# A change to a kernel

A Trainium2 kernel in Tile. Each change is traced through the code before it is run; then its result is given, and at the end why.

## The inputs

From the reference program:

~~~python
D_MODEL = 1024
BATCH = 1
SEQ = 128
DEPTH = 1
DEC_BATCH = 1
DEC_SEQ = 2048
PAST_LEN = 128
GRID_W = 64
MIX_WIDTH = D_MODEL
A_WIDTH = MIX_WIDTH // 2
B_WIDTH = MIX_WIDTH - A_WIDTH
HEAD_DIM = 64
A_HEADS = A_WIDTH // HEAD_DIM
DECAY_LORA = 64
ICLR_LORA = 64
IN_WIDTH = 4 * A_WIDTH + 4 * B_WIDTH
IN_SPLITS = tuple(int(s) for s in np.cumsum([A_WIDTH] * 4 + [B_WIDTH] * 3))
NORM_EPS = 1e-6
GN_EPS = 64e-5
kernel_name = "bidir_rwkv7_shortconv_hybrid_dit_step"
_drawn_inputs = setup_inputs
def setup_inputs(seed: int = 0) -> dict:
    key = jax.random.key(seed)
    ks = jax.random.split(key, 32)
    f32 = jnp.float32
    L = DEPTH
    def nrm(k, shape, s):
        return jax.random.normal(k, shape, f32) * s
    return {
        "x_prompt": nrm(ks[0], (BATCH, SEQ, D_MODEL), 1.0),
        "x_sample": nrm(ks[1], (DEC_BATCH, DEC_SEQ, D_MODEL), 1.0),
        "c": nrm(ks[2], (DEC_BATCH, D_MODEL), 1.0),
        "state_wkv": nrm(ks[3], (DEC_BATCH, DEPTH, 2, A_HEADS, HEAD_DIM, HEAD_DIM), 0.5),
        "c_ctx": nrm(ks[4], (D_MODEL,), 1.0),
        "w_ada": nrm(ks[5], (L, D_MODEL, 3 * D_MODEL), 0.5 * D_MODEL ** -0.5),
        "b_ada": nrm(ks[6], (L, 3 * D_MODEL), 0.02),
        "norm_g": 1.0 + nrm(ks[7], (L, D_MODEL), 0.02),
        "w_in": nrm(ks[8], (L, D_MODEL, IN_WIDTH), D_MODEL ** -0.5),
        "shift_mu": jax.random.uniform(ks[9], (L, 3, A_WIDTH), f32),
        "decay_w0": jax.random.uniform(ks[10], (L, 2, A_WIDTH), f32, -4.0, 1.0),
        "decay_down": nrm(ks[11], (L, 2, D_MODEL, DECAY_LORA), D_MODEL ** -0.5),
        "decay_up": nrm(ks[12], (L, 2, DECAY_LORA, A_WIDTH), 0.5 * DECAY_LORA ** -0.5),
        "iclr_bias": nrm(ks[13], (L, 2, A_WIDTH), 0.5),
        "iclr_down": nrm(ks[14], (L, 2, D_MODEL, ICLR_LORA), D_MODEL ** -0.5),
        "iclr_up": nrm(ks[15], (L, 2, ICLR_LORA, A_WIDTH), 0.5 * ICLR_LORA ** -0.5),
        "kk_scale": 0.85 + nrm(ks[16], (L, A_WIDTH), 0.05),
        "ka_scale": 1.0 + nrm(ks[17], (L, A_WIDTH), 0.05),
        "bonus_rk": nrm(ks[18], (L, A_WIDTH), 0.1),
        "gn_w": 1.0 + nrm(ks[19], (L, A_WIDTH), 0.02),
        "gn_b": nrm(ks[20], (L, A_WIDTH), 0.02),
        "conv_w": nrm(ks[21], (L, 3, B_WIDTH), 3.0 ** -0.5),
        "w_out": nrm(ks[22], (L, MIX_WIDTH, D_MODEL), MIX_WIDTH ** -0.5),
        "final_g": 1.0 + nrm(ks[23], (D_MODEL,), 0.02),
    }
def setup_inputs(seed=0):
    import zlib
    import numpy as np
    out = dict(_drawn_inputs(seed))
    spreads = {}
    factors = {'state_wkv': 8.0, 'gn_w': 8.0, 'gn_b': 8.0, 'final_g': 2.904}
    for name, (base, spread) in spreads.items():
        noise = np.random.default_rng([zlib.crc32(name.encode()), seed]).standard_normal(out[name].shape)
        drawn = base * np.exp(spread * noise) if base else spread * noise
        out[name] = __import__('jax').numpy.asarray(drawn.astype(out[name].dtype))
    for name, factor in factors.items():
        out[name] = (out[name] * factor).astype(out[name].dtype)
    return out
~~~

## The kernel

This version passes the check below. Parts that the changes do not touch are left out, as marked.

~~~python
import numpy as np
from contextlib import ExitStack
import concourse.bass as bass
from concourse import mybir
from concourse.masks import make_identity
F32 = mybir.dt.float32
F32R = mybir.dt.float32r
BF16 = mybir.dt.bfloat16
AF = mybir.ActivationFunctionType
ALU = mybir.AluOpType
PSUM = bass.MemoryType.PSUM
DRAM = bass.MemoryType.DRAM
NT = 2176
NCTX = 128
BLK = [(0, 384), (384, 384), (768, 384), (1152, 384), (1536, 384), (1920, 256)]
THIRD = [(0, 1), (2, 3), (4, 5)]
DEC = 0.6065306597126334
V_MU, V_W0, V_IB, V_KK, V_KA, V_RK, V_GW, V_GB, V_CW, V_NG, V_BSH, V_BSC, V_C, V_CC = (
    0, 12, 20, 28, 32, 36, 40, 44, 48, 60, 68, 76, 84, 92)
NV = 100
D_MU1, D_MUH, D_W0H, D_IBH, D_KA2, D_RKQ, D_GWH, D_GBH, D_CWH = 0, 12, 24, 32, 40, 44, 48, 52, 56
ND = 68
OPS = dict(al0=0, rh0=1, ka0=2, be0=3, be1=0, ka1=1, rh1=2, al1=3)
class Ctx:
    pass
class Pool:
    def __init__(self, K, name, side, bufs=1, space=None):
        kw = dict(space=space) if space else {}
        self.cm = K.tc.tile_pool(name=name, bufs=bufs, side=side, reuse_waits="tile", **kw)
        self.tile = self.cm.__enter__().tile
    def close(self):
        self.cm.__exit__(None, None, None)
def phase1(K):
    nc, tc, A, S = K.nc, K.tc, K.A, K.S
    V, G, P, T = nc.vector, nc.gpsimd, nc.scalar, nc.tensor
# ... lines 36 to 44 left out
    idt = cp.tile([128, 128], F32, name="idt")
    make_identity(nc, idt)
    vec = cp.tile([128, NV], F32, name="vec")
    nc.sync.dma_start(vec[:], A["vec"])
    ones = tp.tile([128, 128], F32, tag="pv", name="ones", bufs=1)
    nc.sync.dma_start(ones[:], A["cst"][:, 0:128])
    onr = cp.tile([128, 128], F32R, name="onr")
    V.tensor_copy(onr[:], ones[:])
    onf = cp.tile([128, 128], F32R, name="onf")
    V.tensor_scalar(onf[:], ones[:], 0.0, 1.0, ALU.mult, ALU.add)
    smask = ca.tile([128, 384], BF16, name="smask")
    eps = cp.tile([128, 1], F32, name="eps")
    V.memset(eps[:], 1e-6)
    nln2 = cp.tile([128, 1], F32, name="nln2")
    V.memset(nln2[:], -0.6931471805599453)
    dv = cp.tile([128, ND], F32, name="dv")
    def ts(o, i, s1, s2=None, o0=ALU.mult, o1=ALU.add, eng=V):
        if s2 is None:
            eng.tensor_scalar(o, i, s1, None, o0)
        else:
            eng.tensor_scalar(o, i, s1, s2, o0, o1)
# ... lines 66 to 73 left out
    def vcol(i):
        return vec[:, i:i + 1]
    def dcol(i):
        return dv[:, i:i + 1]
    def load_up():
        raw = ta_.tile([128, 2, 2, 512], F32, tag="x", name="upraw", bufs=1)
        for h in range(2):
            nc.sync.dma_start(raw[h * 64:h * 64 + 64], A["wup"].rearrange("n (d p) c -> p n d c", d=2))
        parts = ca.tile([128, 8, 512], F32R, tag="upx", name="ups")
        hi, lo = [parts[:, i:i + 4].rearrange("p (n d) c -> p n d c", d=2) for i in (0, 4)]
        for n in range(2):
            V.tensor_copy(hi[:, n], raw[:, n])
            V.tensor_tensor(lo[:, n], raw[:, n], hi[:, n].bitcast(F32), ALU.subtract)
            for d in range(2):
                up[n, d] = (hi[:, n, d], lo[:, n, d])
    kept = set()
    def load_w(cb):
        w = wp.tile([128, 2, 8, 128], F32R, tag="w", name=f"w{cb}_{K.u()}", bufs=4)
        if cb in kept:
            nc.sync.dma_start(w[:].bitcast(F32), S["wsp"][cb])
            return w
        raw = wp.tile([128, 8, 128], F32, tag="wr", name=f"wr{cb}_{K.u()}", bufs=2)
        nc.sync.dma_start(raw[:], A["win"][cb])
        P.copy(w[:, 0], raw[:])
        V.tensor_tensor(w[:, 1], raw[:], w[:, 0].bitcast(F32), ALU.subtract)
        nc.sync.dma_start(S["wsp"][cb], w[:].bitcast(F32))
        kept.add(cb)
        return w
    def run(gen):
        for _ in gen:
            pass
    def make_h(j, x):
        t0, n = BLK[j]
        xt, rt = x
        hh = (hr if j in (0, 3) else hl).tile([128, 2, 8, 384], F32R, tag="h", name=f"h{j}")
# ... lines 109 to 120 left out
    def dense(w, hh, n, nm):
        ps = pmm.tile([128, 384], F32, tag="mm", name=f"mm{nm}_{K.u()}")
        products(ps, w, hh, n, range(8))
        return ps
    def products(ps, w, hh, n, ks):
        for k in ks:
            T.matmul(ps[:, :n], w[:, 0, k], hh[:, 0, k, :n], start=k == 0, stop=False)
            T.matmul(ps[:, :n], w[:, 0, k], hh[:, 1, k, :n], start=False, stop=False)
            T.matmul(ps[:, :n], w[:, 1, k], hh[:, 0, k, :n], start=False, stop=k == 7)
    sc = cp.tile([128, 8, 2], F32, name="silu_c")
    th = tp.tile([128, 8, 2], F32, tag="silth", name="silth")
# ... lines 132 to 136 left out
    def load_x(j, pool=ta_, tag="x"):
        t0, n = BLK[j]
        xt = pool.tile([128, 8, 384], F32, tag=tag, name=f"x{j}")
        nc.sync.dma_start(xt[:, :, :n], A["xt"].rearrange("(k p) t -> p k t", p=128)[:, :, t0:t0 + n])
        return xt
    scp = cp.tile([128, 8, 32], F32, name="scp")
    G.memset(scp[:], 0.0)
    V.tensor_copy(scp[:, :, 0:2], sc[:])
    sel = cp.tile([128, 2], F32, name="sel")
    nc.sync.dma_start(sel[:], A["cst"][:, 512:514])
    def mod_rows(ps, wt, ks):
        for i, k in enumerate(ks):
            q = 32 * (k % 4)
            T.matmul(ps[q:q + 32, :], scp[:, k, :], wt[:, i, :], start=k < 4, stop=k >= 4)
    def parts_of(t_, n, nm, eng):
        hi = ta_.tile([128, 384], F32R, tag="hsh", name=f"hsh{nm}", bufs=1)
        lo = ta_.tile([128, 384], F32R, tag="vt", name=f"hsl{nm}", bufs=1)
        P.copy(hi[:, :n], t_[:, :n])
        eng.tensor_tensor(lo[:, :n], t_[:, :n], hi[:, :n].bitcast(F32), ALU.subtract)
        return hi, lo
    def part_sum(o, t_, n, nm, eng=G):
        hi, lo = parts_of(t_, n, nm, eng)
        ps = pax.tile([128, 384], F32, tag="ax", name=f"ps{nm}")
        T.matmul(ps[:, :n], o[:], hi[:, :n], start=True, stop=False)
        T.matmul(ps[:, :n], o[:], lo[:, :n], start=False, stop=True)
        return ps
    def norm(*a):
        run(norm_steps(*a))
        return xb[a[0]]
    def norm_steps(j, xt, eng=G):
        t0, n = BLK[j]
        acc = ta_.tile([128, 384], F32, tag="kk" if j == 1 else "nrm", name=f"ssq{j}", bufs=1)
        P.activation(acc[:, :n], xt[:, 0, :n], AF.Square)
        for k in range(1, 8):
            sq = ta_.tile([128, 384], F32, tag="t", name=f"sqx{j}_{k}", bufs=2)
# ... lines 172 to 175 left out
        ps = part_sum(onf, acc, n, f"q{j}", eng)
# ... lines 177 to 181 left out
    hsl = [hr.tile([128, 8, 512], F32, tag="h", name="wadas0")]
    hsl += [hl.tile([128, 12, 512], F32, tag="h", name=f"wadas{i}") for i in range(1, 3)]
# ... lines 184 to 187 left out
    def first_products(ws, ks):
        n = BLK[0][1]
        if ks[0] == 0:
            psf.extend(pmm.tile([128, 384], F32, tag="mm", name=f"mmf{i}_{K.u()}") for i in range(len(ws)))
        for ps, w in zip(psf[-len(ws):], ws):
            products(ps, w, hs[0], n, ks)
    psm = {}
    for i, b in enumerate((0, 2, 1, 3)):
        pr = pmm.tile([128, 512], F32, tag="mm", name=f"psrow{b}")
# ... lines 197 to 207 left out
        rows = tp.tile([128, 512], F32, tag="pv", name=f"modrow{b}", bufs=1)
        V.tensor_copy(rows[:], pr[:])
        hf = b % 2
        if hf not in psm:
            psm[hf] = pax.tile([128, 8, 2], F32, tag="ax", name=f"psmod{hf}")
        for cb in range(4):
            T.matmul(psm[hf][:, b // 2 * 4 + cb, :], rows[:, cb * 128:(cb + 1) * 128], sel[:], start=True, stop=True)
        if b >= 2:
            gs = cp.tile([128, 4, 2], F32, name=f"gs{hf}")
            sh = cp.tile([128, 4, 2], F32, name=f"sh{hf}")
# ... lines 218 to 233 left out
    NRAW = 2
    rawl = [cp.tile([128, 6, 66], F32, name=f"rawl{i}") for i in range(NRAW)]
    rawc = [cp.tile([128, 130], F32, name=f"rawc{i}") for i in range(1)]
    for t_ in rawl:
        G.memset(t_[:, :, 0:1], 0.0)
        G.memset(t_[:, :, 65:66], 0.0)
    for t_ in rawc:
        G.memset(t_[:, 0:1], 0.0)
        G.memset(t_[:, 129:130], 0.0)
    NPP = 1
    pp = [[ca.tile([128, 6, 65], F32, name=f"pp{d}_{i}") for i in range(NPP)] for d in range(2)]
    for d in range(2):
        for t_ in pp[d]:
            G.memset(t_[:, :, 64 * d:64 * d + 1], 1.0)
    carry = cp.tile([128, 2, 3, 64], F32, name="vcarry")
    cnt = dict(raw=0, rawc=0, pp=0)
    def rot(lst, key):
        i = cnt[key]
        cnt[key] = i + 1
        return lst[i % len(lst)]
    def lat_off(j):
        return 128 if j == 0 else 0
    def shifted(ps, j, mi, g, nm, bufs=2):
        t0, n = BLK[j]
        lo = lat_off(j)
        R = (n - lo) // 64
        rp = rot(rawl, "raw")
        P.copy(rp[:, :R, 1:65], ps[:, lo:n].rearrange("p (r c) -> p r c", c=64))
        q1 = tp.tile([128, 384], F32, tag="q1", name=f"q1{nm}_{K.u()}", bufs=2)
        P.activation(q1[:, :n], ps[:, :n], AF.Identity, scale=dcol(D_MU1 + mi * 4 + g))
        s = tp.tile([128, 384], F32, tag="sh", name=f"sh{nm}_{K.u()}", bufs=2)
# ... lines 265 to 269 left out
        o = ta_.tile([128, 384], F32, tag="or" if nm == "v" else f"o{nm}", name=f"o{nm}_{K.u()}", bufs=bufs)
        V.scalar_tensor_tensor(o[:, :n], s[:, :n], dcol(D_MUH + mi * 4 + g), q1[:, :n], ALU.mult, ALU.add)
        return o
    def spill(name, g, j, t_, nm):
        t0, n = BLK[j]
        dst = S[f"ops{name[2]}"][OPS[name]] if name in OPS else S[name]
        nc.sync.dma_start(dst[g * 128:(g + 1) * 128, t0:t0 + n], t_[:, :n])
    def mixA(g, j, ws, hh, lw, pre):
        t0, n = BLK[j]
        nch = n // 64
        tl = lambda tag, b=1: (tp if tag == "sg" else ta_).tile([128, 384], F32, tag=tag, name=f"{tag}_{g}_{j}_{K.u()}", bufs=b)
# ... lines 281 to 295 left out
        for d in range(2):
            cs = slice(g * 128, g * 128 + 128)
            def lup(which):
                ps = pmm.tile([128, 384], F32, tag="mm", name=f"up{which}_{K.u()}")
                hi, lo = up[which, d]
                x = lw[which * 2 + d]
                T.matmul(ps[:, :n], hi[:, cs], x[:, :n], start=True, stop=False)
                T.matmul(ps[:, :n], lo[:, cs], x[:, :n], start=False, stop=True)
                return ps
# ... lines 305 to 346 left out
    def gateA(g, j, ws, hh, bsum):
        t0, n = BLK[j]
        tl = lambda tag, b=1: (tp if tag == "sg" else ta_).tile([128, 384], F32, tag=tag, name=f"{tag}_{g}_{j}_{K.u()}", bufs=b)
        wv, wg = ws
        vS = shifted(dense(wv, hh, n, "v"), j, 2, g, "v", 1)
        psv = pax.tile([128, 3, 128], F32, tag="ax", name=f"psv{g}_{j}")
        for i in range(n // 128):
            T.transpose(psv[:, i, :], vS[:, i * 128:(i + 1) * 128], idt[:])
        vt = ta_.tile([128, 3, 128], F32, tag="vt", name=f"vt{g}_{j}", bufs=1)
# ... lines 356 to 360 left out
        mn = ta_.tile([128, 3, 2], F32, tag="vmean", name=f"vmean{g}_{j}", bufs=1)
# ... lines 362 to 374 left out
    def convB(g, j, ws, hh):
        t0, n = BLK[j]
        lo = lat_off(j)
        R = (n - lo) // 64
# ... lines 379 to 381 left out
        ct = tp.tile([128, 384], F32, tag="q1", name=f"ct{g}_{j}", bufs=2)
# ... lines 383 to 385 left out
        def taps(o, prev, mid, nxt):
            ts(o, mid, cw[1])
            if prev is not None:
                V.scalar_tensor_tensor(o, prev, cw[0], o, ALU.mult, ALU.add)
            if nxt is not None:
                V.scalar_tensor_tensor(o, nxt, cw[2], o, ALU.mult, ALU.add)
        o = tp.tile([128, 7, 64], F32, tag="ob", name=f"ob{g}_{j}", bufs=2)
# ... lines 393 to 403 left out
        pv = tp.tile([128, 8, 64], F32, tag="pv", name=f"pv{g}_{j}", bufs=1)
# ... lines 405 to 412 left out
        r1 = 1 + R
# ... lines 414 to 421 left out
    def gateB(g, j, ws, hh, conv):
# ... lines 423 to 425 left out
        R = (n - lo) // 64
# ... lines 427 to 429 left out
        sg = tp.tile([128, 384], F32, tag="sg", name=f"sgb{g}_{j}", bufs=2)
# ... lines 431 to 433 left out
        bsv = tp.tile([128, 7, 64], F32, tag="pv", name=f"bsv{g}_{j}", bufs=1)
        dst = S["mixT"][512 + g * 128:640 + g * 128]
# ... lines 436 to 449 left out
    def gate_rows():
        for b in range(2):
            pr = pmm.tile([128, 512], F32, tag="mm", name=f"psgr{b}")
            for k2 in range(4):
                wt = wp.tile([128, 2, 512], F32, tag="wr", name=f"wgate{b}{k2}", bufs=2)
# ... lines 455 to 457 left out
            rows = tp.tile([128, 512], F32, tag="pv", name=f"gaterow{b}", bufs=1)
# ... lines 459 to 461 left out
            pg = pmm.tile([2, 512], F32, tag="mm", name=f"psgate{b}")
            T.matmul(pg[:], sel[:], rows[:], start=True, stop=True)
            gr = tp.tile([2, 512], F32, tag="pv", name=f"gate{b}", bufs=1)
# ... lines 465 to 468 left out
    def lora_down(j, wd, wi, pre):
        n = BLK[j][1]
        nm = j % 2
        lw = [ta_.tile([128, 384], F32R, tag=f"lw{i}_{nm}", name=f"lw{i}_{j}") for i in range(4)]
        for which, (w, fn) in enumerate(((wd, AF.Tanh), (wi, AF.Copy))):
            ps = pre[which] if pre else dense(w, hs[j], n, f"l{which}")
            f = tp.tile([128, 384], F32, tag="q1", name=f"lf{which}_{j}", bufs=2)
# ... lines 476 to 482 left out
    def coming(j, j2):
        yield from norm_steps(j, load_x(j))
        yield from make_h(j, xb[j])
        yield from norm_steps(j2, load_x(j2))
    for t3, js in enumerate(THIRD):
        wd, wi = wlora if t3 == 0 else (load_w(32), load_w(33))
        lws, pre, conv, sums = {}, {}, {}, {}
        more = coming(*THIRD[t3 + 1]) if t3 < 2 else iter(())
        WA, WB = ((4, 0), (8, 12)), ((20, 24), (28, 16))
        early = gate_rows() if t3 == 0 else iter(())
        def prepare(j):
            if j not in hs:
                if t3 == 0:
                    pre[0] = psf[2:]
                    mraw = ta_.tile([128, 384], F32, tag="t", name="smaskraw", bufs=2)
                    nc.sync.dma_start(mraw[:], A["cst"][:, 128:512])
                    V.tensor_copy(smask[:], mraw[:])
                run(make_h(j, xb[j]))
            lws[j] = lora_down(j, wd, wi, psf[:2] if j == 0 else None)
# ... lines 502 to 528 left out
        def partB(g, j, h, wb):
            if h == 0:
                conv[g, j] = convB(g, j, wb, hs[j])
            else:
                gateB(g, j, wb, hs[j], conv.pop((g, j)))
# ... lines 534 to 552 left out
        for _ in early:
# ... lines 554 to 556 left out
def layout(I):
# ... lines 558 to 577 left out
    cst[:, 128:512] = (np.arange(384) % 64 != 0).astype(np.float32)
    return dict(x=x, xt=xt, win=win, wup=wup, wada=wada, vec=vec, cst=cst)
SCR = {}
for _d in range(2):
    SCR[f"ops{_d}"] = (4, 512, NT)
    SCR[f"pc{_d}"] = (512, 34)
SCR.update(vt=(NT, 512), sg=(512, NT), q=(512, NT), mixT=(1024, NT))
NST = 17
MORD = ("Ff", "GgD", "", "Q")
ON_DVE = ""
LA = 3
ORDER_END = ('LbbbL', 'UU', 'U', '', 'BBB', '', '', '', '')
ORDER = ('LbbbL', '', 'U', 'U', 'U', '', 'BBB', '', '')
def phase2(K):
    nc, tc, A, S = K.nc, K.tc, K.A, K.S
    V, G, P, T = nc.vector, nc.gpsimd, nc.scalar, nc.tensor
    D = nc.sync.dma_start
    MF, MG, ME = (0, 1), (0, 1), (2, 3)
    B = Ctx()
    O = Ctx()
    O.scaled = None
    def setup_first():
        O.r0 = Pool(K, "p2r0", "right")
        O.rI = Pool(K, "p2rI", "right")
        O.r1 = Pool(K, "p2r1", "right")
        O.pm = Pool(K, "p2m", "right", 2, PSUM)
        B.msk = O.r0.tile([128, 4, 128], F32, name="msk")
        B.mkg = O.r0.tile([128, 2, 128], F32, name="mkg")
        for i, j in enumerate((0, 2, 4, 5)):
            D(B.msk[:, i], A["msk"][:, j, 0:128])
        for i, j in enumerate((1, 3)):
            D(B.mkg[:, i], A["msk"][:, j, 64:192])
        B.I2 = O.r0.tile([128, 64], F32, name="I2")
        D(B.I2[:], A["i2"])
        B.idt = O.r0.tile([128, 128], F32, name="idt2")
        D(B.idt[:], A["idt"])
        B.hm = O.r0.tile([128, 2], F32, name="hm")
        D(B.hm[:], A["cst"][:, 514:516])
        B.slots = []
        for i in range(2):
            new_slot(O.r0)
        B.bd = ring(O.r1, 2, [128, 8, 128], "bd", zero)
        B.rr = ring(O.r1, 2, [128, 5, 8, 64], "rr", presetR)
    def new_slot(pool):
        i = len(B.slots)
        B.slots.append([tuple(pool.tile([128, 8, w], F32, tag=f"{n}{i}{d}", name=f"{n}{i}{d}", bufs=1) for n, w in (("F", 128), ("GA", 128), ("Q", 64))) for d in range(2)])
    def spare(i, name, dt):
        tags = ["F10", "GA10", "F11", "GA11", "F00", "F01", "GA00", "GA01"]
        if i >= 8:
            return O.rI.tile([128, 1024], dt, tag="ab", name=name, bufs=2)
        return O.r0.tile([128, 1024], dt, tag=tags[i], name=name, bufs=1)
    def setup_rest():
        O.l0 = Pool(K, "p2l0", "left")
        O.l1 = Pool(K, "p2l1", "left")
        O.p2 = Pool(K, "p2s", "left", 2, PSUM)
        O.pS = Pool(K, "p2S", "left", 4, PSUM)
        O.r2 = Pool(K, "p2r2", "right")
        new_slot(O.r2)
        cp = O.l0
        vec = cp.tile([128, 4], F32, name="vec2")
        D(vec[:], A["vec"][:, V_GW:V_GW + 4])
        B.gwh = cp.tile([128, 4], F32, name="gwh")
        V.tensor_scalar(B.gwh[:], vec[:], 0.5, None, ALU.mult)
        B.geps = cp.tile([128, 1], F32, name="geps")
        V.memset(B.geps[:], 64e-5)
        B.pc = cp.tile([64, 2, 8, 34], F32, name="pc")
        for d in range(2):
            D(B.pc[:, d], S[f"pc{d}"].rearrange("(e c) n -> c e n", c=64))
        lt = ring(O.l1, 2, [128, 2, 8, 128], "stl", lambda t_: presetS(vl(t_)))
        rt = ring(O.l1, 2, [128, 2, 2, 8, 64], "str", presetS)
        B.lt, B.rt = lambda: vl(lt()), rt
        B.bu = O.l1.tile([128, 16, 32], F32, name="bu")
        B.zb = O.l1.tile([128, 2, 8, 128], F32, name="zb")
        zero(B.zb)
    def ring(pool, n, shape, name, init=None):
        l = [pool.tile(shape, F32, name=f"{name}{i}") for i in range(n)]
        if init:
            for t_ in l:
                init(t_)
        st = [0]
        def get():
            st[0] += 1
            return l[(st[0] - 1) % n]
        return get
    def copy(k, dst, src, negate=False):
        if negate:
            if k in ON_DVE:
                V.tensor_scalar(dst, src, -1.0, None, ALU.mult)
            else:
                P.activation(dst, src, AF.Copy, scale=-1.0)
        else:
            (V.tensor_copy if k in ON_DVE else P.copy)(dst, src)
    def zero(t_):
        G.memset(t_[:], 0.0)
    i2b = lambda n: B.I2[:].unsqueeze(1).broadcast_to((128, n, 64))
    def presetR(t_):
        V.tensor_copy(t_[:, 2], i2b(8))
    def vl(t_):
        return t_[:].rearrange("p h u (b t) -> p b h u t", b=2)
    def presetS(t_):
        for hd in range(2):
            V.tensor_copy(t_[0:64, 0, hd], B.I2[0:64].unsqueeze(1).broadcast_to((64, 8, 64)))
    def tl(shape, tag, b, pool=None, dt=F32):
        return (pool or O.l0).tile(shape, dt, tag=tag, name=f"{tag}_{K.u()}", bufs=b)
    stages = []
    for p in range(4):
        for b in range(4):
            stages.append([(0, [(p, 2 + 8 * b + u) for u in range(8)], b), (1, [(p, 2 + 8 * (3 - b) + u) for u in range(8)], 3 - b)])
    stages.insert(15, [(d, [(u // 2, u % 2) for u in range(8)], None) for d in range(2)])
    def load(dst, d, k, units, part):
        a, b = part.start, part.stop
        p, c0 = units[0]
        n = len(units)
        src = S[f"ops{d}"][k]
        if p == units[-1][0]:
            D(dst[part], src[p * 128 + a:p * 128 + b, c0 * 64:(c0 + n) * 64].rearrange("p (u t) -> p u t", t=64))
        else:
            src = src[p * 128:(p + n // 2) * 128, 0:128].rearrange("(g p) t -> p g t", p=128)[part]
            for u in range(2):
                D(dst[part].rearrange("p (g u) t -> p u g t", u=2)[:, u], src[:, :, u * 64:u * 64 + 64])
    def load_v(dst, units):
        if units[0][0] == units[-1][0]:
            p, c0 = units[0]
            D(dst.rearrange("t u h v -> t u (h v)"), S["vt"][c0 * 64:(c0 + 8) * 64, p * 128:(p + 1) * 128].rearrange("(u t) c -> t u c", t=64))
        else:
            for u in range(2):
                D(dst.rearrange("t (g u) h v -> t u g (h v)", u=2)[:, u], S["vt"][u * 64:u * 64 + 64, :].rearrange("t (g c) -> t g c", g=4))
    H0, H1, FULL = slice(0, 64), slice(64, 128), slice(0, 128)
    def make_bd(t_, src):
        copy("b", t_[0:64, :, 64:128], src[0:64])
        copy("c", t_[64:128, :, 0:64], src[64:128])
    def load_stk(t_, g, k, us):
        units = g.units[us]
        p, c0 = units[0]
        src = S[f"ops{g.d}"][k]
        n = 4 if p == units[-1][0] else 2
        for i in range(4 // n):
            dst = t_[0:64, 1, :, us.start + n * i:us.start + n * (i + 1)]
            x = src[(p + i) * 128:(p + i + 1) * 128, c0 * 64:(c0 + n) * 64]
            if t_ is g.rt:
                D(dst.rearrange("c h u t -> c h (u t)"), x.rearrange("(h c) t -> c h t", h=2))
            else:
                for hd in range(2):
                    D(dst[:, hd], x[hd * 64:hd * 64 + 64].rearrange("c (u t) -> c u t", t=64))
    def half(g, n):
        h = n if g.d == 0 else 1 - n
        return slice(h * 4, h * 4 + 4)
    def partL(s):
        st = Ctx()
        st.g = []
        for gi, (d, units, blk) in enumerate(stages[s]):
            g = Ctx()
            st.g.append(g)
            g.d, g.units, g.blk = d, units, blk
            g.rr = B.rr()
            if blk is None:
                for i, k in ((0, 0), (1, 1), (3, 2), (4, 3)):
                    load(g.rr[:, i], d, k, units, FULL)
            else:
                p, c0 = units[0]
                src = S[f"ops{d}"][:, p * 128:(p + 1) * 128, c0 * 64:(c0 + 8) * 64]
                for i, k in ((0, 0), (3, 2)):
                    D(g.rr[:, i:i + 2].rearrange("p k u t -> p k (u t)"), src[k:k + 2].rearrange("k p t -> p k t"))
        return st
    def partM(s, st):
        at = S["at"][s]
        for gi, g in enumerate(st.g):
            d = g.d
            rr = g.rr
            pb, qb = B.bd(), B.bd()
            make_bd(pb, rr[:, 0])
            make_bd(qb, rr[:, 4])
            g.F, g.GA, q = B.slots[s % LA][gi]
            g.Q = q[:].rearrange("p (k u) t -> p k (u t)", u=2)
            def transposes():
                pq = O.pm.tile([128, 4, 128], F32, tag="m", name=f"psQ{s}_{gi}")
                for k in range(4):
                    T.transpose(pq[:, k, :], rr[:, 4, 2 * k:2 * k + 2, :].rearrange("p u t -> p (u t)"), B.idt[:])
                copy("q", g.Q, pq[:])
            def product(h, dst, w, x, mask, nm):
                ps = O.pm.tile([128, 4, 128], F32, tag="m", name=f"ps{nm}{s}_{gi}_{h}")
                for i in range(4):
                    u = h * 4 + i
                    T.matmul(ps[:, i, :].rearrange("p (a b) -> p a b", b=64), w[:, u, :], x[:, :, u, :], start=True, stop=True)
                V.tensor_tensor(dst[:, h * 4:h * 4 + 4, :], ps[:], mask.unsqueeze(1).broadcast_to((128, 4, 128)), ALU.mult)
            def blocks():
                dg = tl([128, 8, 32], "dg", 1, O.rI)
                P.activation(dg[:], g.GA[:, :, 64:96], AF.Identity, scale=B.hm[:, 0:1])
                V.scalar_tensor_tensor(dg[:], g.GA[:, :, 96:128], B.hm[:, 1:2], dg[:], ALU.mult, ALU.add)
                nc.scalar.dma_start(at[gi * 8:gi * 8 + 8].rearrange("u s b j i -> (s b j) u i"), dg[:])
            F = lambda h: product(h, g.F, pb, rr[:, 2:4], B.msk[:, MF[d]], "F")
            GA = lambda h: product(h, g.GA, qb, rr[:, 1::-1], B.mkg[:, MG[d]], "G")
            ops = dict(Q=transposes, F=lambda: F(0), f=lambda: F(1), G=lambda: GA(0), g=lambda: GA(1), D=blocks)
            for piece in MORD:
                for c in piece:
                    ops[c]()
                yield
    def partI(s, st):
        at = S["at"][s]
        ab = tl([128, 32, 32], "ab", 2, O.rI)
        for h in range(2):
            D(ab[h * 64:h * 64 + 64].rearrange("p j i -> p (j i)"), at.rearrange("u s b j i -> (u s b) (j i)"))
        zt = tl([128, 16, 32], "zt", 2, O.rI)
        zf = zt[:].rearrange("p a b -> p (a b)")
        tmp = tl([128, 512], "ztmp", 1, O.rI)
        dg = tl([128, 16], "dgp", 1, O.rI)
        G.memset(zt[:], 0.0)
        for h in range(2):
            G.memset(zf[h * 64:(h + 1) * 64, h:512:34], 1.0)
        G.tensor_copy(dg[:], ab[:].rearrange("p j i -> p (j i)")[:, 1:1024:66])
        G.tensor_scalar(zf[0:64, 1:512:34], dg[0:64], -1.0, None, ALU.mult)
        tv = tmp[:].rearrange("p (j m) -> p j m", m=16)
        G.tensor_tensor(tv, ab[:, :, 0:32:2], dg[:].unsqueeze(1).broadcast_to((128, 32, 16)), ALU.mult)
        G.tensor_tensor(ab[:, :, 1:32:2], ab[:, :, 1:32:2], tv, ALU.subtract)
        for m in range(15):
            j, kn, n = 2 * m, m + 1, 30 - 2 * m
            tv = tmp[:, :kn * 2 * n].rearrange("p (q r i) -> p q r i", r=2, i=n)
            G.tensor_tensor(tv, ab[:, j:j + 2, j + 2:32].unsqueeze(1).broadcast_to((128, kn, 2, n)),
                            zt[:, :kn, j:j + 2].unsqueeze(3).broadcast_to((128, kn, 2, n)), ALU.mult)
            for r in range(2):
                G.tensor_tensor(zt[:, :kn, j + 2:32], zt[:, :kn, j + 2:32], tv[:, :, r], ALU.subtract)
        G.dma_start(S["zt"][s].rearrange("h u s b q i -> (h u s b) (q i)"), zf)
    def first_states(g):
        for u, (p, c) in enumerate(g.units):
            if g.blk is None and c == g.d:
                G.memset(g.sv[0:64, u], 0.0)
            elif g.blk is not None and c == (2 if g.d == 0 else 33):
                D(g.sv[0:64, u], S["sti"][:, g.d, 2 * p:2 * p + 2, :])
    def center_states():
        x = O.rI.tile([64, 16, 64], F32, tag="ab", name="st0", bufs=2)
        D(x[:], A["st0"].rearrange("k d h v -> k (d h) v"))
        mn = O.rI.tile([64, 16], F32, tag="dgp", name="st0mean", bufs=1)
        V.tensor_reduce(mn[:], x[:], mybir.AxisListType.X, ALU.add)
        V.tensor_scalar(mn[:], mn[:], -1.0 / 64, None, ALU.mult)
        V.tensor_tensor(x[:], x[:], mn[:].unsqueeze(2).broadcast_to((64, 16, 64)), ALU.add)
        D(S["sti"].rearrange("k d h v -> k (d h) v"), x[:])
    def partW(s, st):
        for g in st.g:
            g.lt, g.rt = B.lt(), B.rt()
            g.fs, g.gs = (g.lt, g.rt) if g.d == 0 else (g.rt, g.lt)
            g.E = []
        for n in range(2):
            for g in st.g:
                us = half(g, n)
                load_stk(g.fs, g, 2, us)
                load_stk(g.gs, g, 1, us)
                for i in range(2):
                    r = slice(64 - i * 64, 128 - i * 64)
                    copy("g", g.gs[64:128, 1, i, us], g.GA[r, us, 0:64])
                    k = us.start // 2
                    copy("h", g.gs[64:128, 0, :, us.start + i:us.stop:2], g.Q[i * 64:i * 64 + 64, k:k + 2].rearrange("p k (h c) -> p h k c", h=2))
                if n == 0:
                    g.sv = tl([128, 8, 2, 64], "sv", 4)
                    load_v(g.sv[64:128], g.units)
                    first_states(g)
            if n == 0:
                st.zc = tl([128, 16, 32], "zc", 1, O.l1)
                for h in range(2):
                    D(st.zc[h:128:2], S["zt"][s][h].rearrange("u s b q i -> (s b q) u i"))
            yield
    def partU(s, st):
        st.zr = tl([128, 16, 32], "zr", 1, O.l1)
        r = V.transpose(st.zr[:].rearrange("p u i -> p (u i)"), st.zc[:].rearrange("p u i -> p (u i)"))
        if O.scaled is not None:
            tc.add_manual_dep(r.ins, O.scaled.name, mybir.DependencyInfo(mybir.DependencyClass.NoSync, mybir.DependencyReason.DATA), reason="order")
        yield
        pu = O.p2.tile([128, 16, 32], F32, tag="s", name=f"psU{s}")
        rows = [(slice(sl * 64, sl * 64 + 32), slice(sl * 64 + 32, sl * 64 + 64)) for sl in range(2)]
        for u in range(16):
            for r0, r1 in rows:
                T.matmul(pu[r1, u, :], st.g[u // 8].GA[r0, u % 8, 96:128], st.zr[r0, u, :], start=True, stop=True)
        for r0, r1 in rows:
            copy("u", B.bu[r1], pu[r1])
        yield
        pw = O.p2.tile([128, 16, 32], F32, tag="s", name=f"psW{s}")
        for u in range(16):
            for r0, r1 in rows:
                T.matmul(pw[r0, u, :], B.bu[r1, u, :], st.zc[r1, u, :], start=True, stop=True)
        zf = B.zb[:].rearrange("p d u c -> p (d u) c")
        for r0, r1 in rows:
            for r in (r0, r1):
                copy("z", zf[r, :, r], st.zc[r])
            copy("n", zf[r0, :, r1], pw[r0], True)
# ... lines 861 to 864 left out
    def partB(s, st):
        for n in range(2):
            for gi, g in enumerate(st.g):
                us = half(g, n)
                g.E.append(tl([128, 4, 2, 128], "E", 4))
                px = O.p2.tile([128, 4, 128], F32, tag="s", name=f"psX{s}_{gi}_{n}")
                for i in range(4):
                    T.matmul(px[:, i, :], B.zb[:, gi, us.start + i, :], g.F[:, us.start + i, :], start=True, stop=True)
                for hd in range(2):
                    copy("x" if hd else "y", g.fs[64:128, :, hd, us], px[64 - hd * 64:128 - hd * 64].rearrange("p u (b t) -> p b u t", b=2), True)
            yield
            for h2 in range(2):
                for gi, g in enumerate(st.g):
                    us = half(g, n)
                    k = (h2 if g.d == 0 else 1 - h2) * 2
                    pe = O.p2.tile([128, 2, 2, 128], F32, tag="s", name=f"psE{s}_{gi}_{n}{h2}")
                    for i in range(2):
                        for hd in range(2):
                            T.matmul(pe[:, i, hd, :].rearrange("p (b t) -> p b t", b=2), g.lt[:, :, hd, us.start + k + i].rearrange("p b t -> p (b t)"), g.rt[:, :, hd, us.start + k + i], start=True, stop=True)
                    V.tensor_tensor(g.E[n][:, k:k + 2].rearrange("p a b c -> p (a b) c"), pe[:].rearrange("p a b c -> p (a b) c"),
                                    B.msk[:, ME[g.d]].unsqueeze(1).broadcast_to((128, 4, 128)), ALU.mult)
                yield
    def partS(s, st, nxt):
        sp = {}
        for i in range(8):
            for gi, g in enumerate(st.g):
# ... lines 891 to 901 left out
                if i % 4 == 0:
                    sp[gi] = O.pS.tile([128, 4, 2, 64], F32, tag="S", name=f"psS{s}_{gi}_{i}")
# ... lines 904 to 930 left out
        src = ps[64:128].rearrange("p q h v -> p q (h v)")
# ... lines 932 to 939 left out
    def finish(p, blk, y):
# ... lines 941 to 944 left out
        else:
            parts = [(p, slice(0, 512))]
        def fetch(nm, t_):
            if blk is None:
                D(t_[:].rearrange("p (g t) -> p g t", t=128), S[nm][:, 0:128].rearrange("(g p) t -> p g t", p=128))
            else:
                D(t_[:], S[nm][p * 128:(p + 1) * 128, t0:t0 + 512])
# ... lines 952 to 970 left out
        pt = O.p2.tile([128, 512], F32, tag="s", name=f"psT{K.u()}")
# ... lines 972 to 990 left out
    def first(s):
        sts[s] = partL(s)
        yield from partM(s, sts[s])
        partI(s, sts[s])
    def early():
        setup_first()
        center_states()
        for s in range(2):
            yield from first(s)
    def main():
        setup_rest()
        run = lambda gen: [None for _ in gen]
        W = partW(0, sts[0])
# ... lines 1004 to 1009 left out
        for _ in range(3):
            next(bb)
        tail = iter(())
        for s in range(NST):
            st = sts.pop(s)
            more = s + 1 < NST
            W = partW(s + 1, sts[s + 1]) if more else iter(())
# ... lines 1017 to 1019 left out
            def emit(k):
                for c in (ORDER if s < NST - 2 else ORDER_END)[k]:
                    next(gens[c], None)
# ... lines 1023 to 1069 left out
    one = np.ones((64, 64), np.float32)
    m = np.ones((128, 6, 192), np.float32)
    row, col = r[:, None], r[None, :]
# ... lines 1073 to 1079 left out
    return dict(st0=st0, msk=m, i2=i2, idt=np.eye(128, dtype=np.float32))
SCR2 = dict(at=(NST, 16, 2, 2, 32, 32), zt=(NST, 2, 16, 2, 2, 16, 32), nst=(64, 2, 8, 64), sti=(64, 2, 8, 64))
def phase3(K):
    nc, tc, A, S = K.nc, K.tc, K.A, K.S
    V, G, P, T = nc.vector, nc.gpsimd, nc.scalar, nc.tensor
    D = nc.sync.dma_start
    O = Ctx()
    wk = {}
    CONV, ATT = (4, 5, 6, 7), (0, 1, 2, 3)
    TILES = [5, 6, 7, 8, 9, 10, 11, 12, 0, 13, 14, 15, 16, 1, 2, 3, 4]
    AHEAD = TILES[:3]
    z0 = {}
    def load_k(k, hi, lo, eng):
        raw = O.r.tile([128, 1024], F32, tag="raw", name=f"woraw{k}", bufs=2)
        D(raw[:], A["wout"][k * 128:(k + 1) * 128, :])
        P.copy(hi[:], raw[:])
        eng.tensor_tensor(lo[:], raw[:], hi[:].bitcast(F32), ALU.subtract)
        wk[k] = (hi, lo)
    def load_m(pool, i, ks, b):
        t0 = i * 128
        a = "c" if ks is CONV else "a"
        mx = O.r.tile([128, 4, 128], F32, tag="raw", name=f"mx{a}{i}", bufs=2)
        D(mx[:], S["mixT"].rearrange("(k p) t -> p k t", p=128)[:, ks[0]:ks[0] + 4, t0:t0 + 128])
        mh = pool.tile([128, 4, 128], F32R, tag=f"mh{a}", name=f"mh{a}{i}", bufs=b)
        ml = pool.tile([128, 4, 128], F32R, tag=f"ml{a}", name=f"ml{a}{i}", bufs=b)
        P.copy(mh[:], mx[:])
        V.tensor_tensor(ml[:], mx[:], mh[:].bitcast(F32), ALU.subtract)
        return mh, ml
    def products(ps, ms, cs, ks, start, stop):
        mh, ml = ms
        for n, k in enumerate(ks):
            hi, lo = wk[k]
            T.matmul(ps[:], mh[:, n], hi[:, cs], start=start and n == 0, stop=False)
            T.matmul(ps[:], mh[:, n], lo[:, cs], start=False, stop=False)
            T.matmul(ps[:], ml[:, n], hi[:, cs], start=False, stop=stop and n == 3)
    HALF = [slice(0, 512), slice(512, 1024)]
    def weights():
        O.r = Pool(K, "p3r", "right")
        O.pr = Pool(K, "p3pr", "right", 2, PSUM)
        O.pu = O.pr
        for k in CONV:
            load_k(k, *[O.r.tile([128, 1024], F32R, name=f"wo{a}{k}") for a in "hl"], V)
        z0[AHEAD[0]] = O.r.tile([128, 1024], F32, name="z0_0")
    def ahead():
        for i in AHEAD:
            ms = load_m(O.r, i, CONV, 1)
            if i not in z0:
                z0[i] = K.spare(5 + len(z0), f"z0_{i}", F32)
            for h in range(2):
                ps = O.pr.tile([128, 512], F32, tag="u", name=f"psa{i}_{h}")
                products(ps, ms, HALF[h], CONV, True, True)
                P.copy(z0[i][:, HALF[h]], ps[:])
                yield
    def tail():
        O.l = Pool(K, "p3l", "left")
        for k in ATT:
            load_k(k, *[K.spare((8, 9, 4, 5, 0, 1, 2, 3)[k * 2 + n], f"wo{a}{k}", F32R) for n, a in enumerate("hl")], G)
        gb = O.l.tile([128, 2, 1024], F32, name="gb")
        for s in range(2):
            D(gb[:, s], S["gate"][s:s + 1, :].broadcast_to((128, 1024)))
        fg = O.l.tile([128, 1024], F32, name="fg")
        D(fg[:], A["fg"].broadcast_to((128, 1024)))
        eps = O.l.tile([128, 1], F32, name="eps3")
        V.memset(eps[:], 1e-6)
        yield
        def tl(shape, tag, i, dt=F32, b=2):
            return O.l.tile(shape, dt, tag=tag, name=f"{tag}{i}", bufs=b)
        for i in TILES:
# ... lines 1148 to 1158 left out
            for n, cs in enumerate(HALF):
                ps = O.pu.tile([128, 512], F32, tag="u", name=f"psu{i}_{cs.start}")
# ... lines 1161 to 1177 left out
    def rest(gen):
        O.pl = Pool(K, "p3pl", "left", 6, PSUM)
        O.pu = O.pl
        for _ in gen:
            pass
        for p in (O.pl, O.pr, O.l, O.r):
            p.close()
    K.weights, K.ahead, K.tail, K.rest = weights, ahead, tail, rest
def layout3(I):
    f = lambda n: np.asarray(I[n], np.float32)
    return dict(wout=np.ascontiguousarray(f("w_out")[0]), bgate=np.ascontiguousarray(f("b_ada")[:, 2048:]),
                fg=np.ascontiguousarray(f("final_g")[None]))
def build(nc, tc, A, outs):
    K = Ctx()
    K.nc, K.tc, K.A = nc, tc, A
    n = [0]
    def u():
        n[0] += 1
        return n[0]
# ... lines 1197 to 1206 left out
def kernel(**inputs):
# ... lines 1208 to 1210 left out
    L = {**layout(inputs), **layout2(inputs), **layout3(inputs)}
    nc = _bacc.Bacc("TRN2", target_bir_lowering=False, num_devices=1)
    arrays = {f"in_{k}": v for k, v in L.items()}
    A = {k: nc.dram_tensor(f"in_{k}", v.shape, F32, kind="ExternalInput").ap() for k, v in L.items()}
    outs = {"y": nc.dram_tensor("out_y", (NT, 1024), F32, kind="ExternalOutput").ap(),
            "nst": nc.dram_tensor("out_nst", (64, 2, 8, 64), F32, kind="ExternalOutput").ap()}
# ... lines 1217 to 1222 left out
~~~

## The check

Each version is built for the chip and then run in the instruction-level simulator with its race detector on. The run must end, and the outputs must be finite and agree with the reference within bounds. A version can fail by a data race, a semaphore race, a deadlock, NaN or inf, wrong values, a read of memory that it has not written, or a refusal by the build. The simulator fills memory that was never written with NaN and refuses most reads of bytes that still belong to an earlier tile. Tile gives a tile its slot at its first write; tiles of one tag take their slots in the order in which the code first writes them, while other ready work may be reordered; a deadlock over slots is found when the kernel is built.

## Change 1, to the kernel above

~~~diff
--- before.py
+++ after.py
@@ -583,9 +583,10 @@
     SCR[f"pc{_d}"] = (512, 34)
 SCR.update(vt=(NT, 512), sg=(512, NT), q=(512, NT), mixT=(1024, NT))
 NST = 17
-MORD = ("Ff", "GgD", "", "Q")
+MORD = ("F", "GD", "", "Q")
 ON_DVE = ""
 LA = 3
+NRR = 2
 ORDER_END = ('LbbbL', 'UU', 'U', '', 'BBB', '', '', '', '')
 ORDER = ('LbbbL', '', 'U', 'U', 'U', '', 'BBB', '', '')
 def phase2(K):
@@ -616,8 +617,7 @@
         B.slots = []
         for i in range(2):
             new_slot(O.r0)
-        B.bd = ring(O.r1, 2, [128, 8, 128], "bd", zero)
-        B.rr = ring(O.r1, 2, [128, 5, 8, 64], "rr", presetR)
+        B.rr = ring(O.r1, NRR, [128, 5, 8, 64], "rr", presetR)
     def new_slot(pool):
         i = len(B.slots)
         B.slots.append([tuple(pool.tile([128, 8, w], F32, tag=f"{n}{i}{d}", name=f"{n}{i}{d}", bufs=1) for n, w in (("F", 128), ("GA", 128), ("Q", 64))) for d in range(2)])
@@ -647,7 +647,7 @@
         rt = ring(O.l1, 2, [128, 2, 2, 8, 64], "str", presetS)
         B.lt, B.rt = lambda: vl(lt()), rt
         B.bu = O.l1.tile([128, 16, 32], F32, name="bu")
-        B.zb = O.l1.tile([128, 2, 8, 128], F32, name="zb")
+        B.zb = O.l1.tile([128, 2, 8, 64], F32, name="zb")
         zero(B.zb)
     def ring(pool, n, shape, name, init=None):
         l = [pool.tile(shape, F32, name=f"{name}{i}") for i in range(n)]
@@ -703,9 +703,10 @@
             for u in range(2):
                 D(dst.rearrange("t (g u) h v -> t u g (h v)", u=2)[:, u], S["vt"][u * 64:u * 64 + 64, :].rearrange("t (g c) -> t g c", g=4))
     H0, H1, FULL = slice(0, 64), slice(64, 128), slice(0, 128)
-    def make_bd(t_, src):
-        copy("b", t_[0:64, :, 64:128], src[0:64])
-        copy("c", t_[64:128, :, 0:64], src[64:128])
+    def rows64(i):
+        return slice(i * 64, i * 64 + 64)
+    def place(u, hd):
+        return hd if u < 4 else 1 - hd
     def load_stk(t_, g, k, us):
         units = g.units[us]
         p, c0 = units[0]
@@ -744,9 +745,6 @@
         for gi, g in enumerate(st.g):
             d = g.d
             rr = g.rr
-            pb, qb = B.bd(), B.bd()
-            make_bd(pb, rr[:, 0])
-            make_bd(qb, rr[:, 4])
             g.F, g.GA, q = B.slots[s % LA][gi]
             g.Q = q[:].rearrange("p (k u) t -> p k (u t)", u=2)
             def transposes():
@@ -754,20 +752,22 @@
                 for k in range(4):
                     T.transpose(pq[:, k, :], rr[:, 4, 2 * k:2 * k + 2, :].rearrange("p u t -> p (u t)"), B.idt[:])
                 copy("q", g.Q, pq[:])
-            def product(h, dst, w, x, mask, nm):
-                ps = O.pm.tile([128, 4, 128], F32, tag="m", name=f"ps{nm}{s}_{gi}_{h}")
+            def product(dst, w, x, mask, nm):
+                ps = [O.pm.tile([128, 4, 128], F32, tag="m", name=f"ps{nm}{s}_{gi}_{m}") for m in range(2)]
                 for i in range(4):
-                    u = h * 4 + i
-                    T.matmul(ps[:, i, :].rearrange("p (a b) -> p a b", b=64), w[:, u, :], x[:, :, u, :], start=True, stop=True)
-                V.tensor_tensor(dst[:, h * 4:h * 4 + 4, :], ps[:], mask.unsqueeze(1).broadcast_to((128, 4, 128)), ALU.mult)
+                    for m in range(2):
+                        for hd in range(2):
+                            u, r = m * 4 + i, rows64(hd)
+                            T.matmul(ps[m][rows64(place(u, hd)), i, :].rearrange("p (a b) -> p a b", b=64), w[r, u, :], x[r, :, u, :], start=True, stop=True)
+                for m in range(2):
+                    V.tensor_tensor(dst[:, m * 4:m * 4 + 4, :], ps[m][:], mask.unsqueeze(1).broadcast_to((128, 4, 128)), ALU.mult)
             def blocks():
                 dg = tl([128, 8, 32], "dg", 1, O.rI)
                 P.activation(dg[:], g.GA[:, :, 64:96], AF.Identity, scale=B.hm[:, 0:1])
                 V.scalar_tensor_tensor(dg[:], g.GA[:, :, 96:128], B.hm[:, 1:2], dg[:], ALU.mult, ALU.add)
                 nc.scalar.dma_start(at[gi * 8:gi * 8 + 8].rearrange("u s b j i -> (s b j) u i"), dg[:])
-            F = lambda h: product(h, g.F, pb, rr[:, 2:4], B.msk[:, MF[d]], "F")
-            GA = lambda h: product(h, g.GA, qb, rr[:, 1::-1], B.mkg[:, MG[d]], "G")
-            ops = dict(Q=transposes, F=lambda: F(0), f=lambda: F(1), G=lambda: GA(0), g=lambda: GA(1), D=blocks)
+            ops = dict(Q=transposes, F=lambda: product(g.F, rr[:, 0], rr[:, 2:4], B.msk[:, MF[d]], "F"),
+                       G=lambda: product(g.GA, rr[:, 4], rr[:, 1::-1], B.mkg[:, MG[d]], "G"), D=blocks)
             for piece in MORD:
                 for c in piece:
                     ops[c]()
@@ -822,8 +822,7 @@
                 load_stk(g.fs, g, 2, us)
                 load_stk(g.gs, g, 1, us)
                 for i in range(2):
-                    r = slice(64 - i * 64, 128 - i * 64)
-                    copy("g", g.gs[64:128, 1, i, us], g.GA[r, us, 0:64])
+                    copy("g", g.gs[64:128, 1, i, us], g.GA[rows64(place(us.start, i)), us, 0:64])
                     k = us.start // 2
                     copy("h", g.gs[64:128, 0, :, us.start + i:us.stop:2], g.Q[i * 64:i * 64 + 64, k:k + 2].rearrange("p k (h c) -> p h k c", h=2))
                 if n == 0:
@@ -855,23 +854,29 @@
                 T.matmul(pw[r0, u, :], B.bu[r1, u, :], st.zc[r1, u, :], start=True, stop=True)
         zf = B.zb[:].rearrange("p d u c -> p (d u) c")
         for r0, r1 in rows:
-            for r in (r0, r1):
-                copy("z", zf[r, :, r], st.zc[r])
-            copy("n", zf[r0, :, r1], pw[r0], True)
+            for r, c in ((r0, slice(0, 32)), (r1, slice(32, 64))):
+                copy("z", zf[r, :, c], st.zc[r])
+            copy("n", zf[r0, :, 32:64], pw[r0], True)
         yield
     ynew = {}
     held = {}
     pend = []
     def partB(s, st):
         for n in range(2):
+            px = []
+            for gi, g in enumerate(st.g):
+                g.E.append(tl([128, 4, 2, 128], "E", 4))
+                px.append(O.p2.tile([128, 4, 128], F32, tag="s", name=f"psX{s}_{gi}_{n}"))
+            for i in range(4):
+                for gi, g in enumerate(st.g):
+                    u = half(g, n).start + i
+                    for r in range(2):
+                        T.matmul(px[gi][rows64(r if gi == 0 else 1 - r), i, :], B.zb[rows64(r), gi, u, :], g.F[rows64(r), u, :], start=True, stop=True)
             for gi, g in enumerate(st.g):
                 us = half(g, n)
-                g.E.append(tl([128, 4, 2, 128], "E", 4))
-                px = O.p2.tile([128, 4, 128], F32, tag="s", name=f"psX{s}_{gi}_{n}")
-                for i in range(4):
-                    T.matmul(px[:, i, :], B.zb[:, gi, us.start + i, :], g.F[:, us.start + i, :], start=True, stop=True)
                 for hd in range(2):
-                    copy("x" if hd else "y", g.fs[64:128, :, hd, us], px[64 - hd * 64:128 - hd * 64].rearrange("p u (b t) -> p b u t", b=2), True)
+                    r = place(us.start, hd)
+                    copy("x" if hd else "y", g.fs[64:128, :, hd, us], px[gi][rows64(r if gi == 0 else 1 - r)].rearrange("p u (b t) -> p b u t", b=2), True)
             yield
             for h2 in range(2):
                 for gi, g in enumerate(st.g):
~~~

### Trace

1. Hunks in order.
- `MORD` drops "f", "g"; `NRR = 2` is new.
- `setup_first`: ring `bd` removed; `rr` ring sized by `NRR`, still 2.
- `B.zb` shrinks to [128,2,8,64].
- `make_bd` replaced by `rows64`, `place`.
- `partM`: `pb`, `qb` and their copies removed.
- `product`: two tag "m" PSUM tiles (pool `p2m`, bufs 2), 64-row matmuls, two mask multiplies; `ops` rebuilt on `rr[:, 0]`, `rr[:, 4]`.
- `partW`: copy "g" reads GA rows by `place`.
- `partU`: `zf` columns become 0:32 and 32:64.
- `partB`: both `px` (tag "s", pool `p2s`, bufs 2) live together, 64-row matmuls, new copy rows.

2. Constants. `MORD` still has four pieces, so `partM` yields 4 times per group, 8 per stage, as before. The letters F, G, D, Q all exist in the new `ops`. `partB` yields 1+2 per `n`, 6 in total, unchanged. The driver `main` is partly left out, and it sees the same counts.

3. Removed block. The `bd` ring takes with it its GpSimd zeroing, the ScalarE copies "b" and "c", and TensorE's waits on those copies. TensorE now reads `rr[:, 0]` and `rr[:, 4]` directly. `partL` writes slots 0,1 and 3,4 by DMA (`for i, k in ((0, 0), (3, 2))`, two slots each), and `presetR` writes slot 2. Every slot read has a writer on the same tile, which Tile tracks. Two SBUF tiles of 4096 B per partition are freed, and `zb` falls from 8192 to 4096 B, so space only shrinks.

4. Values of `product`. Old layout: `t_[0:64, :, 64:128] = src[0:64]`, so head 0 (contraction rows 0:64) landed on output rows 64:128 and head 1 on rows 0:64, for every unit. New layout: head `hd` lands at `rows64(place(u, hd))`, rows hd for u<4 and rows 1−hd for u≥4. Shapes: `w[r, u, :]` is [64,64], `x[r, :, u, :]` is [64,2,64], the output [64,2,64]. Starts are 0 or 64, legal tile positions. Does the mask depend on the half? The multiply applies `mask` over all 128 rows, so units 0–3 now meet the other half of `msk`/`mkg`. The lines of `layout2` that fill `m` are left out; this stays open and is not guessed.

5. Slots of tag "m". `ps[0]` is first written at i=0, m=0 and `ps[1]` at i=0, m=1: two live tiles, two slots. The next `product` waits for the previous multiplies, which depend only on earlier work, and `pq` takes one slot afterwards. No cycle forms. Each tile is 4·128·4 = 2048 B, exactly one bank.

6. Issue order in `product`, from `for i … for m … for hd`:
- i=0, m=0, u=0, hd=0: array rows 0:64, bank of `ps[0]`, partitions 0:64, columns 0:128.
- i=0, m=0, hd=1: rows 64:128, same bank, partitions 64:128.
- i=0, m=1, u=4, hd=0: rows 0:64, bank of `ps[1]`, partitions 64:128.
- i=0, m=1, hd=1: rows 64:128, `ps[1]`, partitions 0:64.
- i=2, m=0: as the first two, columns 256:384. i=3, m=1 (u=7): as the last two, columns 384:512.

So consecutive matmuls come from different row tiles (0 and 64) and write one bank. Do they collide?

7. The rule. The Trainium skill, "TensorE: Matmul & The Clock Gate", states that matmuls start and end in program order, but that matmuls on distinct row groups run concurrently, starting a few ns apart. Queue order therefore does not keep the pair of step 6 apart. The Trainium skill, "PSUM — Partial Sum Buffer", quotes the tiling guide: column tiles may share a bank on disjoint partitions, while different row tiles cannot access one bank at the same time, and software must synchronise them. The same page's measured collision is narrower, two row tiles into one bank × quadrant, and its terms give bank × quadrant as the unit.

8. Quadrants per row tile. In `ps[0]`, row tile 0 always writes quadrants 0–1 and row tile 64 always quadrants 2–3, since `place` is fixed for u<4. In `ps[1]`, row tile 0 always writes quadrants 2–3 and row tile 64 quadrants 0–1. Within `product` no bank × quadrant is written by two row tiles. The passing `partU` has the same kind of pattern on printed lines: `pu[r1, u, :]` gets row tile 0 into partitions 32:64 and row tile 64 into 96:128 of one bank, back to back; `pw` gets row tiles 32 and 96 into quadrants 0 and 2. That version passed the detector, which agrees with the measured bank × quadrant unit. The closing line is `ps[m][rows64(place(u, hd)), i, :]`, whose partitions depend only on (m, hd).

9. Across slot reuse. A new `ps[0]` in a slot last used as `ps[1]` swaps the mapping, but its first write waits on the release of the old tile, which follows the VectorE multiply, which follows all old matmuls. That chain orders it.

10. Written-bits. Every new matmul has `start=True, stop=True`. Each clears bits over its bank × two quadrants and overwrites its columns; nothing accumulates, and earlier data stays. Both halves and all four `i` are written before `ps[m][:]` is read: 16 matmuls × 64 × 128 fill both banks.

11. `blocks` and `partI`. `dg` row p takes GA columns 64:96 or 96:128 by `hm`, row by row, so `at[u, s]` holds whichever head sits in half s for that unit. `partI` treats (u, s, b) independently, and `zc` returns with partitions (s b q). `partU` pairs `GA[r0, u % 8, 96:128]` with `st.zr[r0, u, :]` in the same half. The head placement cancels per unit.

12. Copy "g". For us.start=0: i=0 reads rows 0:64, head 0. For us.start=4: i=0 reads rows 64:128, head 0 by step 4. Halves never straddle u=4, so `place(us.start, i)` holds for all four units.

13. `zb`. For sl=0 the old block sat in columns 0:64; for sl=1 in 64:128, now moved to 0:64. Rows r0 get zc at 0:32 and −pw at 32:64; rows r1 get zc at 32:64; r1 × 0:32 keeps the zero from `zero(B.zb)` and is never rewritten. The 64×64 blocks equal the old diagonal blocks.

14. `partB`. gi=0: r=0 writes `px[0]` rows 0:64, r=1 rows 64:128; gi=1: r=0 writes `px[1]` rows 64:128, r=1 rows 0:64. The mapping is fixed per tile, so each quadrant has one row tile. lhsT [64,64] and rhs [64,128] start on the same partition. The copy for gi=1, us=4:8 (n=0), hd=0: r=place(4,0)=1, reads rows64(0), which row tile 64 wrote from F rows 64:128, head 0. For gi=0, n=0, hd=0: r=0, rows 0:64, head 0. Both match.

15. Slots of "s" and "E". Two `px` fill both "s" slots; their readers, the ScalarE copies, need only matmuls already issued and `g.fs` free; `pe` follows after release. `E` tiles are first written later, in the old order.

16. Weighing. Indices, yields, slots and written bytes all close. The riskiest new access is the back-to-back pair of row tiles into one bank in `product` and `partB`; the quoted guide forbids it by bank, the measurement by bank × quadrant, and the fixed partition mapping of steps 8 and 14 keeps quadrants disjoint. If it fails, a PSUM conflict there comes first, then mask halves from the unseen lines. The forecast is a pass.

Verdict before the run: it passes the check (chance of passing: 66 in 100).

### Result

The version passed the check.

## Why change 1 passed

A near version failed with a data race:

~~~text
PsumBankConflict: PSUM bank conflict (core 0): PE WRITE(psF0_0_0_9293) and the earlier PE WRITE(psF0_0_0_9293) both use PSUM bank 6, partitions 64-95, and nothing orders them: the earlier instruction is PE instruction #5052 and engine PE is only synchronized with PE instructions through #4994. PSUM collision: two Tensor Engine matmuls from different row tiles (stationary operands at SBUF partitions 64 and 0, tiling mode 64x64) write the same PSUM bank quadrant (partitions 64-127 and 64-127) without ordering. The PE array runs different row tiles of one tiling mode concurrently; on trn2 this is NRT error 1004 (PSUM_COLLISION) at 4 or more fp32 columns per matmul and silently wrong sums at 1-2 [cut]
~~~

From that version to this one (the hunks that bear on the fault; 2 others are left out):

~~~diff
--- before.py
+++ after.py
@@ -753,12 +753,13 @@
                     T.transpose(pq[:, k, :], rr[:, 4, 2 * k:2 * k + 2, :].rearrange("p u t -> p (u t)"), B.idt[:])
                 copy("q", g.Q, pq[:])
-            def product(h, dst, w, x, mask, nm):
-                ps = O.pm.tile([128, 4, 128], F32, tag="m", name=f"ps{nm}{s}_{gi}_{h}")
-                for i in range(2):
+            def product(dst, w, x, mask, nm):
+                ps = [O.pm.tile([128, 4, 128], F32, tag="m", name=f"ps{nm}{s}_{gi}_{m}") for m in range(2)]
+                for i in range(4):
                     for m in range(2):
                         for hd in range(2):
-                            u, r = m * 4 + h * 2 + i, rows64(hd)
-                            T.matmul(ps[rows64(place(u, hd)), m * 2 + i, :].rearrange("p (a b) -> p a b", b=64), w[r, u, :], x[r, :, u, :], start=True, stop=True)
-                V.tensor_tensor(dst[:].rearrange("p (m u) c -> p m u c", m=2)[:, :, h * 2:h * 2 + 2], ps[:].rearrange("p (m u) c -> p m u c", m=2), mask.unsqueeze(1).unsqueeze(1).broadcast_to((128, 2, 2, 128)), ALU.mult)
+                            u, r = m * 4 + i, rows64(hd)
+                            T.matmul(ps[m][rows64(place(u, hd)), i, :].rearrange("p (a b) -> p a b", b=64), w[r, u, :], x[r, :, u, :], start=True, stop=True)
+                for m in range(2):
+                    V.tensor_tensor(dst[:, m * 4:m * 4 + 4, :], ps[m][:], mask.unsqueeze(1).broadcast_to((128, 4, 128)), ALU.mult)
             def blocks():
                 dg = tl([128, 8, 32], "dg", 1, O.rI)
~~~

The riskiest place is `product`, where back-to-back matmuls from row tiles 0 and 64 write one PSUM bank. The message states the rule: different row tiles of one tiling mode run concurrently and must not write the same bank quadrant unordered. The Trainium skill, "PSUM — Partial Sum Buffer", measures the same for bank × quadrant, while the guide it quotes forbids a shared bank outright; a simulator pass does not settle that wider wording on the chip.

The line that holds is `ps[m][rows64(place(u, hd)), i, :]`, one tile per `m`. `place` flips at u=4, so within `ps[0]` row tile 0 always writes partitions 0:64 and within `ps[1]` always 64:128; each quadrant has one row tile. `partB` does the same with `px[gi][rows64(r if gi == 0 else 1 - r), i, :]`.

The near version put both `m` into one tile, `ps[rows64(place(u, hd)), m * 2 + i, :]`. For h=0, i=0: u=0, hd=1 (row tile 64) writes partitions 64:128, and the next matmul, u=4, hd=0 (row tile 0), writes 64:128 of the same bank at other columns. That matches the message: `psF0_0_0`, stationary operands at 64 and 0, partitions 64-127 twice. It is the first such pair in issue order.

The trace in hindsight. Step 8 decided it: each `m` has its own tile and partitions depend only on (m, hd), so each quadrant has one row tile; step 14 did the same for `px`. Step 13 stands: no copy targets r1 × 0:32 of `zb`. Step 4 left the mask halves open, because the lines of `layout2` that fill `m` are left out; the pass settles that the masks fit both halves on these inputs. Step 2 rested on the partly left-out `main`. The doubt of bank against bank × quadrant is settled for the checker only, by the message.

To carry over. When a 128-row matmul is split into 64-row tiles, list for each PSUM tile which row tile writes each quadrant. If the output partitions of a row tile flip with a loop index, check that the flipped units go to a different PSUM tile, or that a wait or an explicit drain orders them.
